# A change to a kernel

A Trainium2 kernel in Tile. Each change is traced through the code before it is run; then its result is given, and at the end why.

## The inputs

From the reference program:

~~~python
D_MODEL = 1024
BATCH = 1
SEQ = 1024
DEPTH = 1
MEM_LEN = 256
EPS = 1e-6
ATTN_HEADS = 8
ATTN_KV_HEADS = 2
ATTN_HEAD_DIM = 64
ATTN_GROUP = ATTN_HEADS // ATTN_KV_HEADS
WINDOW = 128
ATTN_BLOCK = 128
ROPE_THETA = 10000.0
DN_HEADS = 4
DN_HEAD_K = 128
DN_HEAD_V = 128
DN_CONV = 5
DN_CHUNK = 64
N_DIRS = 2
CROSS_HEADS = 4
CROSS_HEAD_DIM = D_MODEL // CROSS_HEADS
D_FF = -(-8 * D_MODEL // (3 * 256)) * 256
ATTN_WIDTH = ATTN_HEADS * ATTN_HEAD_DIM
DN_WIDTH = DN_HEADS * DN_HEAD_V
MIX_WIDTH = ATTN_WIDTH + DN_WIDTH
DN_QKV = DN_HEADS * (2 * DN_HEAD_K + DN_HEAD_V)
IN_SIZES = [ATTN_WIDTH, ATTN_KV_HEADS * ATTN_HEAD_DIM, ATTN_KV_HEADS * ATTN_HEAD_DIM,
            DN_QKV, DN_WIDTH, N_DIRS * DN_HEADS, N_DIRS * DN_HEADS]
IN_COLS = int(np.sum(IN_SIZES))
IN_SPLITS = [int(v) for v in np.cumsum(IN_SIZES)[:-1]]
kernel_name = 'hybrid_swa_gdn_memory_block'
_drawn_inputs = setup_inputs
def setup_inputs(seed: int = 0) -> dict:
    key = jax.random.key(seed)
    ks = jax.random.split(key, 24)
    f32 = jnp.float32
    def dense(k, fan_in, fan_out):
        return jax.random.normal(k, (DEPTH, fan_in, fan_out), f32) * fan_in ** -0.5
    def gain(k, n):
        return 1.0 + 0.02 * jax.random.normal(k, (DEPTH, n), f32)
    x = jax.random.normal(ks[0], (BATCH, SEQ, D_MODEL), f32)
    mem = jax.random.normal(ks[1], (BATCH, MEM_LEN, D_MODEL), f32)
    offsets = jax.random.randint(ks[2], (BATCH, 1), 0, 4096, dtype=jnp.int32)
    positions = jnp.arange(SEQ, dtype=jnp.int32)[None, :] + offsets
    dt = jnp.exp(jax.random.uniform(ks[3], (DEPTH, N_DIRS, DN_HEADS), f32)
                 * (np.log(0.1) - np.log(0.001)) + np.log(0.001))
    return {
        'x': x,
        'mem': mem,
        'positions': positions,
        'g_mix_pre': gain(ks[4], D_MODEL),
        'w_in': dense(ks[5], D_MODEL, IN_COLS),
        'conv_w': jax.random.normal(ks[6], (DEPTH, DN_CONV, DN_QKV), f32) * DN_CONV ** -0.5,
        'a_log': jnp.log(jax.random.uniform(ks[7], (DEPTH, N_DIRS, DN_HEADS), f32, 1.0, 16.0)),
        'dt_bias': dt + jnp.log(-jnp.expm1(-dt)),
        'g_dn_out': gain(ks[8], DN_HEAD_V),
        'attn_sink': 0.5 * jax.random.normal(ks[9], (DEPTH, ATTN_HEADS), f32),
        'w_out': dense(ks[10], MIX_WIDTH, D_MODEL),
        'g_mix_post': gain(ks[11], D_MODEL),
        'g_cross_pre': gain(ks[12], D_MODEL),
        'g_mem': gain(ks[13], D_MODEL),
        'w_cq': dense(ks[14], D_MODEL, D_MODEL),
        'w_ckv': dense(ks[15], D_MODEL, 2 * D_MODEL),
        'w_co': dense(ks[16], D_MODEL, D_MODEL),
        'g_cross_post': gain(ks[17], D_MODEL),
        'g_ffn_pre': gain(ks[18], D_MODEL),
        'w_gate_up': dense(ks[19], D_MODEL, 2 * D_FF),
        'w_down': dense(ks[20], D_FF, D_MODEL),
        'g_ffn_post': gain(ks[21], D_MODEL),
    }
def setup_inputs(seed=0):
    import zlib
    import numpy as np
    out = dict(_drawn_inputs(seed))
    spreads = {}
    factors = {'g_dn_out': 3.718,
     'attn_sink': 8.0,
     'g_mix_post': 3.567,
     'g_cross_pre': 4.563,
     'g_mem': 2.925,
     'g_cross_post': 13.354,
     'g_ffn_pre': 11.726,
     'g_ffn_post': 21.67}
    for name, (base, spread) in spreads.items():
        noise = np.random.default_rng([zlib.crc32(name.encode()), seed]).standard_normal(out[name].shape)
        drawn = base * np.exp(spread * noise) if base else spread * noise
        out[name] = __import__('jax').numpy.asarray(drawn.astype(out[name].dtype))
    for name, factor in factors.items():
        out[name] = (out[name] * factor).astype(out[name].dtype)
    return out
~~~

## The kernel

This version passes the check below. Parts that the changes do not touch are left out, as marked.

~~~python
import math
from contextlib import ExitStack
import numpy as np
import concourse.bass as bass
import concourse.tile as tile
from concourse import mybir
from concourse._compat import with_exitstack
F32 = mybir.dt.float32
F32R = mybir.dt.float32r
I32 = mybir.dt.int32
AF = mybir.ActivationFunctionType
ALU = mybir.AluOpType
AX = mybir.AxisListType
PSUM = bass.MemoryType.PSUM
DRAM = bass.MemoryType.DRAM
P = 128
S = 1024
D = 1024
KT = D // P
NT = S // P
HALF = 512
FF = 2816
EPS = 1e-6
NEG = -1.0e30
AHEAD = 300
ML = 256
EARLY = 4
ORDER_1 = "D0 P0 D1 P1 D2 P2 D3 P3 B0 B1".split()
ORDER_2 = "G0 G1 G2 G3 L0 L1 V A4 A0 A1 W L2 L3 W W A2 A3 W".split()
ORDER_3 = ("M " + "s01 W K " * 5 + "s01 K " * 3 + "s01 V V").split()
_NAMES = ["ident", "mUi", "mLi", "m5", "m6", "band0", "band1", "band2", "mU", "mL", "ones"]
_AT = {n: i * P for i, n in enumerate(_NAMES)}
_ROPE_AT = len(_NAMES) * P
_NCONST = _ROPE_AT + 2
# ... lines 35 to 66 left out
):
# ... lines 68 to 72 left out
        def dump(name, ap):
            pass
    def f32(ap):
        return ap.bitcast(F32)
    def bc(ap, axis, shape):
        return ap.unsqueeze(axis).to_broadcast(list(shape))
    def split(hi, lo, src, scale=None, eng=None):
        if scale is None:
            nc.scalar.copy(hi, src)
            (eng or nc.vector).tensor_tensor(lo, src, f32(hi), ALU.subtract)
        else:
            nc.scalar.activation(hi, src, AF.Identity, scale=scale)
            nc.vector.scalar_tensor_tensor(lo, src, scale, f32(hi), ALU.mult, ALU.subtract)
    def pool(name, bufs, **kw):
        return tc.tile_pool(name=name, bufs=bufs, reuse_waits="tile", **kw)
    cst = ctx.enter_context(pool("cst", 1))
    off = ctx.enter_context(pool("off", 1, side="right"))
    nc.gpsimd.memset(off.tile([P, 8], F32, name="off"), 0.0)
    dram = ctx.enter_context(tc.tile_pool(name="dram", bufs=1, space=DRAM))
    wp = ctx.enter_context(pool("wp", 2))
    def load_w(src, k, n, eng=None, after=None):
        with tc.high_priority(AHEAD):
            raw = wp.tile([P, k, n], F32, tag="wraw", name="wraw")
            with ExitStack() as order_:
                if after:
                    order_.enter_context(tc.issue_after(after.ins))
                nc.sync.dma_start(raw, src.rearrange("(k p) n -> p k n", p=P))
            hi = wp.tile([P, k, n], F32R, tag="whi", name="whi")
            lo = wp.tile([P, k, n], F32R, tag="wlo", name="wlo")
            split(hi, lo, raw, eng=eng)
        return hi, lo
    ident = cst.tile([P, P], F32, name="ident")
    mhalf = cst.tile([P, 16], F32, name="mhalf")
    nc.gpsimd.memset(mhalf, -0.5)
    cols = cst.tile([P, P], F32, name="cols")
# ... lines 108 to 110 left out
    C = sm.tile([P, C1 - C0], F32, name="C")
    mU_r = sm.tile([P, P], F32R, name="mU_r")
    mL_r = sm.tile([P, P], F32R, name="mL_r")
    prm = sm.tile([P, 24], F32, name="prm")
    nega = sm.tile([P, 8], F32, name="nega")
# ... lines 116 to 119 left out
    pcv = ExitStack()
# ... lines 121 to 123 left out
    CE = early.tile([P, 400], F32, name="CE")[:, 0:_NCONST - C1]
    cm = {n: (C[:, a - C0:a - C0 + P] if a < C1 else CE[:, a - C1:a - C1 + P]) for n, a in _AT.items() if n != "ident"}
    rope_f, rope_s = (CE[:, _ROPE_AT - C1 + i:_ROPE_AT - C1 + i + 1] for i in range(2))
    def rstd_of(rs, ss, n, eps):
        w = ss.shape[-1]
        nc.gpsimd.tensor_scalar(rs, ss, n, eps, ALU.mult, ALU.add)
        nc.gpsimd.tensor_tensor(rs, rs, mhalf[:, :w], ALU.pow)
    gain_at = {"cross": 60, "mem": 60 + KT, "ffn": 60 + 2 * KT}
    r0 = 60 + 3 * KT
    def gain(n, k):
        return cols[:, gain_at[n] + k:gain_at[n] + k + 1]
    gdn = cols[:, r0:r0 + 1]
    sink = prm[:, 16:24]
    d_q = dram.tile([512, S], F32, name="d_q")
    d_k = dram.tile([P, S], F32, name="d_k")
    d_v = dram.tile([NT, P, P], F32, name="d_v")
    d_gate = dram.tile([512, S], F32, name="d_gate")
    d_kv = [dram.tile([NT, P, 2, 4, P], F32, name=f"d_kv{g}") for g in range(2)]
    d_pz = [[dram.tile([NT, P, 2, 2, P], F32, name=f"d_pz{g}{d}") for d in range(2)] for g in range(2)]
    d_u = [dram.tile([2, NT, P, P], F32, name=f"d_u{g}") for g in range(2)]
    d_inv = [[dram.tile([2, 2, NT, 4, 32, 32], F32, name=f"d_inv{g}{i}") for i in range(2)] for g in range(2)]
    d_beta = dram.tile([64, P], F32, name="d_beta")
    d_mix = dram.tile([D, S], F32, name="d_mix")
    d_mk = dram.tile([D, ML], F32, name="d_mk")
    d_mv = dram.tile([2, P, D], F32, name="d_mv")
    d_x1 = dram.tile([S, D], F32, name="d_x1")
    d_x2 = dram.tile([S, D], F32, name="d_x2")
# ... lines 151 to 156 left out
    def small():
        return ps.tile([P, 512], F32, tag="ps", name="ps")
    xts = [t1.tile([P, D], F32, tag="xt", name="xt", bufs=6) for _ in range(6)]
    gmix = t1.tile([P, D], F32, tag="gmix", name="gmix", bufs=1)
# ... lines 161 to 167 left out
    for hf in range(2):
        hi = hx.tile([P, KT, HALF], F32R, name=f"hhi{hf}")
        lo = hx.tile([P, KT, HALF], F32R, name=f"hlo{hf}")
        for j in range(4):
            t = 4 * hf + j
            xt = xts[t] if t < 6 else t1.tile([P, D], F32, tag="xt", name="xt", bufs=6)
            if t >= 6:
                nc.sync.dma_start(xt, x[t * P:(t + 1) * P, :])
            junk = t1.tile([P, D], F32, tag="junk", name="junk", bufs=1)
            ss = t1.tile([P, 1], F32, tag="ss", name="ss", bufs=4)
            nc.scalar.activation(junk, xt, AF.Square, accum_out=ss)
            rs = t1.tile([P, 1], F32, tag="rs", name="rs", bufs=4)
# ... lines 180 to 190 left out
    rows = early.tile([P, P], F32, name="rows")
# ... lines 192 to 196 left out
    pt = small()
# ... lines 198 to 208 left out
    def gemm_b(whi, wlo, act, psums, nk=KT):
        for ah, p_ in zip(act, psums):
            for k in range(nk):
                for i, (w, a) in enumerate(((whi, 0), (whi, 1), (wlo, 0))):
                    nc.tensor.matmul(p_, w[:, k, :], ah[a][:, k, :], start=(k == 0 and i == 0),
                                     stop=(k == nk - 1 and i == 2))
    def proj(src_cols, eng=None):
        whi, wlo = load_w(src_cols, KT, P, eng)
        pp = [pg.tile([P, 512], F32, tag="pg", name="pg") for _ in range(2)]
        gemm_b(whi, wlo, hT, pp)
        return pp
# ... lines 220 to 223 left out
    def conv(pp, ci):
        cp = tcv.tile([P, S + 4], F32, tag="cp", name="cp", bufs=2)
        nc.gpsimd.memset(cp[:, 0:2], 0.0)
        nc.gpsimd.memset(cp[:, S + 2:S + 4], 0.0)
        acc = tcv.tile([P, S], F32, tag="acc", name="acc", bufs=3)
# ... lines 229 to 236 left out
    def dcols(i, h):
        return w_in[:, 768 + (4 * i + h) * P:768 + (4 * i + h + 1) * P]
    ws = [load_w(dcols(i, 0), KT, P, after=xload[t]) for i, t in ((1, 1), (0, 3))]
    pps = [[None, None], [None, None]]
    for hf in range(2):
        for i in range(2):
            pps[i][hf] = pg.tile([P, 512], F32, tag="pg", name="pg")
# ... lines 244 to 247 left out
    wab = t1.tile([P, KT, 16], F32, tag="wab", name="wab", bufs=1)
    nc.sync.dma_start(wab, w_in[:, 2816:2832].rearrange("(k p) n -> p k n", p=P))
    wabr = t1.tile([P, KT, P], F32R, tag="wabr", name="wabr", bufs=1)
# ... lines 251 to 253 left out
    abT = t1.tile([32, S], F32, tag="abT", name="abT", bufs=1)
    for hf in range(2):
        pp = pg.tile([P, 512], F32, tag="pg", name="pg")
# ... lines 257 to 261 left out
    pt = small()
# ... lines 263 to 265 left out
    ab = t1.tile([P, NT, 16], F32, tag="ab", name="ab")
# ... lines 267 to 269 left out
    def s64(n):
        return t1.tile([P, NT, 8], F32, tag=n, name=n)
# ... lines 272 to 283 left out
    G = sm.tile([P, 2, 4, NT], F32, name="G")
    beta = sm.tile([P, 2, 4, NT], F32, name="beta")
# ... lines 286 to 292 left out
    ghi = sm.tile([P, 2, 4, NT], F32, name="ghi")
    glo = sm.tile([P, 2, 4, NT], F32, name="glo")
    ghr = t1.tile([P, 2, 4, NT], F32R, tag="ghr", name="ghr")
# ... lines 296 to 298 left out
    pt = small()
    pv = pt[:, 0:192].rearrange("p (s d n) -> p s d n", s=3, d=2)
# ... lines 301 to 304 left out
    EG = sm.tile([P, 3, 2, 4, NT], F32, name="EG")
    pv = pt[:, 0:192].rearrange("p (s d h c) -> p s d h c", s=3, d=2, h=4)
# ... lines 307 to 309 left out
    MAGIC = 12582912.0
# ... lines 311 to 313 left out
    sinT = rt.tile([P, S], F32, name="sinT")
    cosT = rt.tile([P, S], F32, name="cosT")
    for hf in range(2):
        sl = slice(hf * HALF, (hf + 1) * HALF)
        posi = t1.tile([P, HALF], I32, tag="posi", name="posi", bufs=1)
        nc.sync.dma_start(posi, positions[0, sl].partition_broadcast(P))
        ang = t1.tile([P, HALF], F32, tag="ang", name="ang", bufs=1)
        nc.vector.tensor_copy(ang, posi)
        nc.vector.tensor_scalar(ang, ang, rope_f, None, ALU.mult)
        rn = t1.tile([P, HALF], F32, tag="rn", name="rn", bufs=1)
# ... lines 324 to 335 left out
    pt = small()
    nc.tensor.transpose(pt[0:64, 0:P], beta.rearrange("p d h c -> p (d h c)"), ident)
    bT = sm.tile([64, P], F32, name="bT")
    nc.scalar.copy(bT, pt[0:64, 0:P])
    nc.sync.dma_start(d_beta, bT)
    nEG = sm.tile([P, 2, 4, NT], F32, name="nEG")
    nc.vector.tensor_scalar(nEG, EG[:, 0], -1.0, None, ALU.mult)
    dmask = sm.tile([P, 4, 32], F32, name="dmask")
# ... lines 344 to 346 left out
    def together(gens):
        gens = list(gens)
        while gens:
            gens = [g for g in gens if next(g, g) is not g]
    def prep(h, kc, qc, vc):
        g, hh = h // 2, h % 2
        def part(b):
            c4 = slice(4 * b, 4 * b + 4)
            def turned(src):
                p_ = small()
                for j in range(4):
                    o = (4 * b + j) * P
                    nc.tensor.transpose(p_[:, j * P:(j + 1) * P], src[:, o:o + P], ident)
                return p_.rearrange("p (c n) -> p c n", c=4)
            pa = small()
            n = 0
            for d, (mi, ml) in enumerate((("mUi", mL_r), ("mLi", mU_r))):
                for part in (ghi, glo):
                    gm = t2.tile([P, 4, P], F32R, tag="gm", name="gm")
# ... lines 366 to 368 left out
            E = t2.tile([P, 4, P], F32, tag="E", name="E")
            nc.scalar.activation(E, pa.rearrange("p (c n) -> p c n", c=4), AF.Exp)
            kv = t2.tile([P, 4, 4, P], F32, tag="kv", name="kv")
            for src, i, n, e in ((kc, 0, 1.0, EPS), (qc, 3, float(P), P * EPS)):
                yield
                pk = turned(src)
                ss = t2.tile([P, 4], F32, tag="ss4", name="ss4", bufs=4)
                for j in range(4):
                    jk = t2.tile([P, P], F32, tag="jk", name="jk")
                    nc.scalar.activation(jk, pk[:, j, :], AF.Square, accum_out=ss[:, j:j + 1])
                rs = t2.tile([P, 4], F32, tag="rs4", name="rs4", bufs=4)
# ... lines 380 to 390 left out
            for i in (2, 3):
# ... lines 392 to 395 left out
                if i == 2:
                    U = t2.tile([P, 4, P], F32, tag="U", name="U")
                    nc.vector.tensor_tensor(U, p_, E, ALU.mult)
                    nc.sync.dma_start(d_u[g][hh, c4].rearrange("c p n -> p c n"), U)
                else:
                    pc = t2.tile([P, 4, P], F32, tag="pc", name="pc")
                    nc.vector.tensor_tensor(pc, p_, E, ALU.mult)
                    for d, mi in enumerate(("mUi", "mLi")):
                        pm = t2.tile([P, 4, P], F32, tag="pm", name="pm")
# ... lines 405 to 407 left out
    def base_inverse(g):
        V = tb.tile([P, 32, 32], F32, tag="V", name="V", bufs=1)
# ... lines 410 to 413 left out
        bB = tb.tile([P, 32], F32, tag="bB", name="bB", bufs=1)
# ... lines 415 to 417 left out
        A = tb.tile([P, 32, 32], F32, tag="A", name="A", bufs=1)
# ... lines 419 to 423 left out
        tmp = tb.tile([P, 256], F32, tag="tmpb", name="tmpb", bufs=1)
# ... lines 425 to 437 left out
    def levels(h):
        g, hh = h // 2, h % 2
        def blocks(name):
            return tl_.tile([P, NT, 32], F32, tag=name, name=name, bufs=1)
        def fetch(dst, i, d):
            nc.sync.dma_start(dst, d_inv[g][i][d, hh].rearrange("c b r s -> (b r) c s"))
# ... lines 444 to 455 left out
        def part(b):
            c4 = slice(4 * b, 4 * b + 4)
            def wide(name):
                return tl_.tile([P, 4, P], F32, tag=name, name=name, bufs=2)
            L5, L6, D5, D6 = wide("L5"), wide("L6"), wide("D5"), wide("D6")
            Z = [wide("Z0"), wide("Z1")]
# ... lines 462 to 472 left out
            def pair(lt, mv, dd, w):
                yield
                p_ = small()[:, 0:4 * w].rearrange("p (c n) -> p c n", c=4)
                for c in range(4):
                    nc.tensor.matmul(p_[:, c, :], lt[:, c, :], mv[:, c, :], start=True, stop=True)
                bs = tl_.tile([P, 4, 64], F32, tag="bs", name="bs", bufs=2)[:, :, 0:w]
                nc.scalar.copy(bs, p_)
                yield
                p_ = small()[:, 0:4 * w].rearrange("p (c n) -> p c n", c=4)
                for c in range(4):
                    nc.tensor.matmul(p_[:, c, :], dd[:, c, :], bs[:, c, :], start=True, stop=True)
                return p_
            p_ = yield from pair(L5, m5[:, c4, :], D5, 32)
            z5 = tl_.tile([P, 4, 32], F32, tag="z5", name="z5", bufs=2)
# ... lines 487 to 491 left out
            mov6 = tl_.tile([P, 4, 64], F32, tag="mov6", name="mov6", bufs=2)
# ... lines 493 to 502 left out
    def window(n, g):
# ... lines 504 to 508 left out
        kr = tw.tile([P, 384], F32, tag="kr", name="kr", bufs=1)[:, 0:w]
        qr = tw.tile([P, 4, P], F32, tag="qr", name="qr", bufs=1)
# ... lines 511 to 513 left out
        vr = tw.tile([P, 3, 64], F32, tag="vr", name="vr", bufs=1)[:, 0:nb]
        nc.sync.dma_start(vr, d_v[k0:k1, :, 64 * g:64 * g + 64].rearrange("c p e -> p c e"))
        khi = tw.tile([P, 384], F32R, tag="khi", name="khi")[:, 0:w]
        klo = tw.tile([P, 384], F32R, tag="klo", name="klo", bufs=1)[:, 0:w]
        nc.scalar.copy(khi, kr)
        nc.gpsimd.tensor_tensor(klo, kr, f32(khi), ALU.subtract)
        vhi = tw.tile([P, 3, 2, 64], F32R, tag="vhi", name="vhi")[:, 0:nb]
        vlo = tw.tile([P, 3, 2, 64], F32R, tag="vlo", name="vlo")[:, 0:nb]
# ... lines 522 to 524 left out
        qs = tw.tile([P, 4, P], F32R, tag="qs", name="qs")
        nc.scalar.copy(qs, qr)
        nc.gpsimd.tensor_tensor(qs[64:128], qr[64:128], f32(qs[64:128]), ALU.subtract)
        m4 = tw.tile([P, 4], F32, tag="m4", name="m4")
        ssum = tw.tile([P, 4], F32, tag="ssum", name="ssum")
        pr = []
        for hh in range(4):
            pp = pw.tile([P, 512], F32, tag="pw", name="psw")
            for i, kk in enumerate((khi, klo)):
                nc.tensor.matmul(pp[:, 0:w], qs[:, hh, :], kk, start=(i == 0), stop=(i == 1))
            sc = tw.tile([P, 384], F32, tag="sc", name="sc", bufs=8)
# ... lines 536 to 539 left out
        nm = tw.tile([P, 4], F32, tag="nm", name="nm")
# ... lines 541 to 544 left out
        es = tw.tile([P, 4], F32, tag="es", name="es")
# ... lines 546 to 552 left out
        po = pw.tile([P, 4, P], F32, tag="pow", name="pow", bufs=1)
        for j in range(nb):
            pp = pw.tile([P, 512], F32, tag="pw", name="ptw")
            for hh in range(4):
                nc.tensor.transpose(pp[:, hh * P:(hh + 1) * P], pr[hh][:, j * P:(j + 1) * P], ident)
            ph = tw.tile([P, 512], F32R, tag="ph", name="ph")
            pl = tw.tile([P, 512], F32R, tag="pl", name="pl")
# ... lines 560 to 563 left out
        ao = tw.tile([P, 2, P], F32, tag="ao", name="ao", bufs=1)
        nc.scalar.copy(ao[0:64], po[0:64, 0:4:2, :])
        nc.scalar.copy(ao[64:128], po[64:128, 1:4:2, :])
        nc.sync.dma_start(d_mix[g * 256:(g + 1) * 256, tok].rearrange("(k p) t -> p k t", p=P), ao)
    def next_windows():
        for _ in range(2):
            last = wins[-1] if wins else None
            if wins_done[0] < 2 * NT:
                wins.append(window(wins_done[0] % NT, wins_done[0] // NT))
                next(wins[-1])
            wins_done[0] += 1
            if last:
                next(last, None)
    wins, wins_done = [], [0]
    kqv = {0: kqv0}
    def delta_proj(h):
        kqv[h] = kqv.get(h, [])
        for i in (1, 0, 2)[len(kqv[h]):]:
            kqv[h].append(conv(proj(dcols(i, h), nc.gpsimd), 4 * i + h))
    def issue(order, table):
        for o in order:
            table[o[0]](*(int(c) for c in o[1:]))
    issue(ORDER_1, {"D": delta_proj, "P": lambda h: prep(h, *kqv[h]), "B": base_inverse})
    pp_.close()
    pcv.close()
    pss.close()
    pw = p12.enter_context(pool("pw", 2, space=PSUM, side="right"))
    ps = pgs.enter_context(pool("psl", 2, space=PSUM))
    tw = p12.enter_context(pool("tw", 2))
    tl_ = p1.enter_context(pool("tl", 2))
    def attn_proj(ct):
        pp = proj(w_in[:, ct * P:(ct + 1) * P])
        dst = d_q[ct * P:(ct + 1) * P, :] if ct < 4 else d_k
        for hf in range(2):
            sl = slice(hf * HALF, (hf + 1) * HALF)
            rop = trp.tile([P, HALF], F32, tag="rop", name="rop")
            sn = trp.tile([P, HALF], F32, tag="rot", name="sn")
            rot = trp.tile([P, HALF], F32, tag="rot2", name="rot2")
# ... lines 602 to 608 left out
    def value_proj():
        pp = proj(w_in[:, 640:768])
        for hf in range(2):
            vT = trp.tile([P, HALF], F32, tag="rot", name="vT")
            nc.scalar.copy(vT, pp[hf])
            pt = pw.tile([P, 512], F32, tag="pw", name="ptv")
            for j in range(4):
                nc.tensor.transpose(pt[:, j * P:(j + 1) * P], vT[:, j * P:(j + 1) * P], ident)
            vt = trp.tile([P, 4, P], F32, tag="rop", name="vt")
            nc.scalar.copy(vt, pt.rearrange("p (c n) -> p c n", c=4))
            nc.sync.dma_start(d_v[4 * hf:4 * hf + 4].rearrange("c p n -> p c n"), vt)
    def gate_proj(h):
        pp = proj(w_in[:, 2304 + h * P:2304 + (h + 1) * P])
        for hf in range(2):
            gt = trp.tile([P, HALF], F32, tag="rop", name="gt")
            nc.scalar.activation(gt, pp[hf], AF.Silu)
            nc.sync.dma_start(d_gate[h * P:(h + 1) * P, hf * HALF:(hf + 1) * HALF], gt)
    issue(ORDER_2, {"A": attn_proj, "V": value_proj, "G": gate_proj, "L": levels, "W": next_windows})
    dump("d_q", d_q); dump("d_k", d_k); dump("d_gate", d_gate); dump("d_v", d_v)
    p1.close()
    pgs.close()
    p2 = ExitStack()
    pc = p2.enter_context(pool("pc", 5, space=PSUM))
    t3 = p2.enter_context(pool("t3", 2, side="right"))
    def scan(g):
        hs = slice(2 * g, 2 * g + 2)
        QUAD = [P, 2, 2, P]
        DH = [(d, h) for d in range(2) for h in range(2)]
        def tl(name, shape=QUAD, **kw):
            return t3.tile(shape, F32, tag=f"{name}{g}", name=name, **kw)
        def bank():
            return pc.tile(QUAD, F32, tag="pc", name="psc")
        def mm(out, lt, rt):
            for d, h in DH:
                nc.tensor.matmul(out[:, d, h, :], lt[:, d, h, :], rt[:, d, h, :], start=True, stop=True)
        st, first, late = None, [], None
        for step in range(NT):
            last = step == NT - 1
# ... lines 647 to 651 left out
            def eg(i):
                return bc(EG[:, i, :, hs, step], 3, QUAD)
            if step == 0:
                R = kv[:, :, :, 1, :]
            else:
                pk = bank()
                mm(pk, kv[:, :, :, 2, :], st)
                R = kv[:, :, :, 1, :]
                for d, h in DH:
                    nc.vector.scalar_tensor_tensor(R[:, d, h, :], pk[:, d, h, :], nEG[:, d, 2 * g + h, step:step + 1],
                                                   kv[:, d, h, 1, :], ALU.mult, ALU.add)
            yield
            pv = bank()
            mm(pv, pz[:, :, :, 1, :], R)
            if not last:
                vg = tl("vg", bufs=1)
                nc.vector.tensor_tensor(vg, pv, eg(1), ALU.mult)
            vn = tl("vn", bufs=1)
            nc.scalar.copy(vn, pv)
            yield
            S1 = None
            if not last:
                pS = bank()
                mm(pS, kv[:, :, :, 0, :], vg)
                S1 = tl("S")
                if step == 0:
                    nc.vector.tensor_copy(S1, pS)
                else:
                    for d, h in DH:
                        nc.vector.scalar_tensor_tensor(S1[:, d, h, :], st[:, d, h, :], EG[:, 2, d, 2 * g + h, step:step + 1],
                                                       pS[:, d, h, :], ALU.mult, ALU.add)
            yield
            half = step < NT // 2
            o = tl("of", bufs=4) if half else tl("ol")
            po = bank()
            mm(po, pz[:, :, :, 0, :], vn)
            if step == 0:
                nc.scalar.copy(o, po)
            else:
                pq = bank()
                mm(pq, kv[:, :, :, 3, :], st)
                nc.vector.tensor_tensor(o, pq, eg(0), ALU.mult)
                nc.vector.tensor_tensor(o, o, po, ALU.add)
            st = S1
            if late:
                late()
            if half:
                first.append(o)
                yield
                continue
# ... lines 702 to 704 left out
            for d in range(2):
                nc.sync.dma_start(gt[:, d], d_gate[rows_, cs[d] * P:(cs[d] + 1) * P].rearrange("(h p) t -> p h t", p=P))
                eng.tensor_tensor(o[:, d], o[:, d], first[cs[1]][:, 1 - d], ALU.add)
            sq = tl("osq")
            ss = tl("oss", [P, 2, 2])
# ... lines 710 to 712 left out
            rstd_of(rs.rearrange("p d h -> p (d h)"), ss.rearrange("p d h -> p (d h)"), 1.0 / P, EPS)
            eng.tensor_tensor(o, o, bc(rs, 3, QUAD), ALU.mult)
            def late(o=o, sq=sq, gt=gt, cs=cs):
                pt = bank()
                for d, h in DH:
                    nc.tensor.transpose(pt[:, d, h, :], o[:, d, h, :], ident)
                flat = "p d h n -> p (d h n)"
                nc.vector.scalar_tensor_tensor(sq.rearrange(flat), pt.rearrange(flat), gdn, gt.rearrange(flat),
                                               ALU.mult, ALU.mult)
                for d in range(2):
                    nc.sync.dma_start(d_mix[rows_.start + 512:rows_.stop + 512, cs[d] * P:(cs[d] + 1) * P]
                                      .rearrange("(h p) t -> p h t", p=P), sq[:, d])
# ... lines 725 to 727 left out
    mk = p2.enter_context(pool("mk", 1))
    mT = [mk.tile([P, KT, ML], F32R, name=f"mT{i}") for i in range(2)]
    def memory_norm():
        mn = []
        for t in range(2):
            mt = wp.tile([P, D], F32, tag="wraw", name="mt")
            nc.sync.dma_start(mt, mem[t * P:(t + 1) * P, :])
            jk = f32(wp.tile([P, D], F32R, tag="whi", name="mjk"))
            ss = mk.tile([P, 1], F32, tag="mss", name="mss", bufs=2)
            nc.scalar.activation(jk, mt, AF.Square, accum_out=ss)
            rs = mk.tile([P, 1], F32, tag="mrs", name="mrs", bufs=2)
            rstd_of(rs, ss, 1.0 / D, EPS)
            nc.vector.tensor_scalar(mt, mt, rs, None, ALU.mult)
            mn.append(mt)
        for k2 in range(KT // 2):
            pt = pc.tile([P, 2, ML], F32, tag="pc", name="ptm")
            for i in range(2):
                k = 2 * k2 + i
                for j in range(2):
                    nc.tensor.transpose(pt[:, i, j * P:(j + 1) * P], mn[j][:, k * P:(k + 1) * P], ident)
            for i in range(2):
                k = 2 * k2 + i
                split(mT[0][:, k, :], mT[1][:, k, :], pt[:, i], gain("mem", k))
    kv_done = [0, 0]
    def next_keys():
        ct = kv_done[0]
        kv_done[0] += 1
        whi, wlo = load_w(w_ckv[:, ct * P:(ct + 1) * P], KT, P, nc.gpsimd)
        pp = pc.tile([P, 512], F32, tag="pc", name="pck")[:, 0:ML]
        for k in range(KT):
            for i, (w, a) in enumerate(((whi, 0), (whi, 1), (wlo, 0))):
                nc.tensor.matmul(pp, w[:, k, :], mT[a][:, k, :], start=(k == 0 and i == 0), stop=(k == KT - 1 and i == 2))
        cv = mk.tile([P, ML], F32, tag="cv", name="cv", bufs=2)
        nc.scalar.copy(cv, pp)
        nc.sync.dma_start(d_mk[ct * P:(ct + 1) * P, :], cv)
    def next_values():
        ch = kv_done[1]
        kv_done[1] += 1
        pp = [pc.tile([P, 512], F32, tag="pc", name="pcv") for _ in range(2)]
        for kp in range(4):
            whi, wlo = load_w(w_ckv[kp * 256:(kp + 1) * 256, D + ch * 512:D + (ch + 1) * 512], 2, 512)
            for t in range(2):
                for kk in range(2):
                    k = 2 * kp + kk
                    for i, (w, a) in enumerate(((whi, 0), (whi, 1), (wlo, 0))):
                        nc.tensor.matmul(pp[t], mT[a][:, k, t * P:(t + 1) * P], w[:, kk, :], start=(k == 0 and i == 0),
                                         stop=(k == KT - 1 and i == 2))
        for t in range(2):
            vv = mk.tile([P, 512], F32, tag="vv", name="vv", bufs=1)
            nc.scalar.copy(vv, pp[t])
            nc.sync.dma_start(d_mv[t, :, ch * 512:(ch + 1) * 512], vv)
    scans = [scan(g) for g in range(2)]
    def scan_step(pairs):
        for _ in range(4):
            for s_ in pairs:
                next(s_, None)
    issue(ORDER_3, {"s": lambda *gs: scan_step([scans[g] for g in gs]), "W": next_windows, "M": memory_norm,
# ... lines 785 to 787 left out
    dump("d_mix", d_mix)
    p2.close()
    p12.close()
    if stop == 2:
        return
    p3 = ExitStack()
    pg = p3.enter_context(pool("pg3", 4, space=PSUM))
    pn = p3.enter_context(pool("pn3", 2, space=PSUM, side="right"))
    px = p3.enter_context(pool("px3", 2, space=PSUM, side="right"))
    L0 = ExitStack()
    LX = ExitStack()
    opB = LX.enter_context(pool("opB", 1))
    b0, b1, b2 = (f"b{i}" for i in range(3))
    opB_first = [opB.tile([P, KT, HALF], t, tag=n, name=n) for n, t in ((b0, F32R), (b1, F32), (b2, F32R))]
    opB3 = LX.enter_context(pool("opB3", 1))
    opA = LX.enter_context(pool("opA", 1, side="right"))
    places = {"s1": ((opB, b0), (opB3, "b3")), "s2": ((opB, b1), (opB, b2))}
    def operand(pool_, tag):
        if tag in places:
            return [p_.tile([P, KT, HALF], F32R, tag=t, name=t) for p_, t in places[tag]]
        return [pool_.tile([P, KT, HALF], F32R, tag=f"{tag}{i}", name=f"{tag}{i}") for i in range(2)]
    def turn_norm(xn, gname, his, los, pin=False):
        for k in range(KT):
            pt = pn.tile([P, 512], F32, tag="pn", name="ptn")
            for j in range(4):
                t = nc.tensor.transpose(pt[:, j * P:(j + 1) * P], xn[j][:, k * P:(k + 1) * P], ident)
                if pin and k + j == 0:
                    tc.keep_in_program_order(t)
            split(his[:, k, :], los[:, k, :], pt, gain(gname, k))
    def gpost_tile(pool_, g):
        t = pool_.tile([P, D], F32, tag="gpost", name="gpost", bufs=1)
        nc.sync.dma_start(t, g[0].partition_broadcast(P))
        nc.scalar.mul(t, t, math.sqrt(D))
        return t
    XR = 4
    def mid_gemm(tz, act, w, gp, res, dst, hf, between=None):
        zs = [tz.tile([P, D], F32, tag="z", name="z", bufs=4) for _ in range(4)]
        sss = [tz.tile([P, 2], F32, tag="zss", name="zss", bufs=8) for _ in range(4)]
        for ch in range(2):
# ... lines 827 to 829 left out
            pp = [pg.tile([P, 512], F32, tag="pg", name="pmg") for _ in range(4)]
            for kp in range(4):
                whi, wlo = load_w(w[kp * 256:(kp + 1) * 256, cs], 2, 512)
                for t in range(4):
                    tt = slice(t * P, (t + 1) * P)
                    for kk in range(2):
                        k = 2 * kp + kk
                        for i, (w_, a) in enumerate(((whi, 0), (whi, 1), (wlo, 0))):
                            nc.tensor.matmul(pp[t], act[a][:, k, tt], w_[:, kk, :], start=(k == 0 and i == 0),
                                             stop=(k == KT - 1 and i == 2))
# ... lines 840 to 843 left out
        for t in range(4):
            tok = slice(hf * HALF + t * P, hf * HALF + (t + 1) * P)
            z = zs[t]
            xr = tz.tile([P, D], F32, tag="xr", name="xr", bufs=XR)
            nc.sync.dma_start(xr, res[tok, :])
            rs = tz.tile([P, 1], F32, tag="prs", name="prs", bufs=4)
# ... lines 850 to 853 left out
            s2 = tz.tile([P, 1], F32, tag="ps2", name="ps2", bufs=4)
            nc.scalar.activation(xr, z, AF.Square, accum_out=s2)
            r2 = tz.tile([P, 1], F32, tag="pr2", name="pr2", bufs=4)
# ... lines 857 to 862 left out
    kr_ = [kvp.tile([P, KT, ML], F32R, name=f"kr{i}") for i in range(2)]
    vr_ = [kvp.tile([P, 2, D], F32R, name=f"vr{i}") for i in range(2)]
# ... lines 865 to 867 left out
    mxT = [operand(opA, "s0"), [opB_first[0], opB3.tile([P, KT, HALF], F32R, tag="b3", name="b3")]]
    LR = ExitStack()
    raws = [LR.enter_context(pool("raw0", 1, side="right")).tile([P, KT, HALF], F32, name="mraw"), opB_first[1]]
# ... lines 871 to 879 left out
    h2T = [[opB.tile([P, KT, HALF], F32R, tag=b1, name=b1), opB_first[2]]]
# ... lines 881 to 884 left out
    for hl, raw, src in ((kr_, mtp.tile([P, KT, ML], F32, name="mkr"), d_mk.rearrange("(k p) t -> p k t", p=P)),
                         (vr_, mtp.tile([P, 2, D], F32, name="mvr"), d_mv.rearrange("t p n -> p t n"))):
# ... lines 887 to 892 left out
    def cross_q(hf):
        q = operand(opB, ("s1", "s2")[hf])
        for ct in range(KT):
            whi, wlo = load_w(w_cq[:, ct * P:(ct + 1) * P], KT, P, nc.gpsimd)
            pp = [pg.tile([P, 512], F32, tag="pg", name="pcq")]
            gemm_b(whi, wlo, h2T[hf:hf + 1], pp)
            split(q[0][:, ct, :], q[1][:, ct, :], pp[0])
        return q
    def cross_attention(q):
        for h in range(4):
            prs = []
            mxs = tx.tile([P, 4], F32, tag="cmx", name="cmx")
            sums = tx.tile([P, 4], F32, tag="csum", name="csum")
            for tp in range(2):
                pp = px.tile([P, 2, ML], F32, tag="px", name="pcs")
# ... lines 908 to 916 left out
                pr = tx.tile([P, 2, ML], F32, tag="cpr", name="cpr", bufs=4)
# ... lines 918 to 925 left out
            for kt in range(2):
                pt = pn.tile([P, 512], F32, tag="pn", name="pct")
                for t in range(4):
                    nc.tensor.transpose(pt[:, t * P:(t + 1) * P], prs[t // 2][:, t % 2, kt * P:(kt + 1) * P], ident)
                ph = tx.tile([P, 512], F32R, tag="cph", name="cph", bufs=2)
                pl = tx.tile([P, 512], F32R, tag="cpl", name="cpl", bufs=2)
                split(ph, pl, pt)
                pts.append((ph, pl))
            for j in range(2):
                po = px.tile([P, 512], F32, tag="px", name="pco")
# ... lines 936 to 948 left out
    X22 = [opC.tile([P, KT // 2, HALF], F32R, name=f"x22{i}") for i in range(2)]
    L3 = ExitStack()
    tr = L3.enter_context(pool("tr", 1))
    raw = tr.tile([P, KT, HALF], F32, name="xraw")
    tz = L3.enter_context(pool("tz2", 1, side="right"))
    gp = gpost_tile(tz, g_cross_post)
    HK = KT // 2
    def blocks(t):
        return t[:, 0:HK], t[:, HK:KT]
# ... lines 958 to 960 left out
    def turned_k(xn, k):
        pt = pn.tile([P, 512], F32, tag="pn", name="ptn")
        for j in range(4):
            nc.tensor.transpose(pt[:, j * P:(j + 1) * P], xn[j][:, k * P:(k + 1) * P], ident)
        return pt
    for k in range(KT):
        pt = turned_k(xn, k)
# ... lines 968 to 972 left out
    for k in range(HK):
        p0, p1 = turned_k(xn, k), turned_k(xn, k + HK)
        g0, g1 = gain("ffn", k), gain("ffn", k + HK)
        x12, t1, t2_, t3_ = (tr.tile([P, HALF], F32, name=f"r{i}", tag=f"r{i}") for i in range(4))
# ... lines 977 to 987 left out
    NF = FF // P
    NB = NF // 2
    d_a = {n: dram.tile([NB, P, HALF], F32, name=f"d_a{n}") for n in ("11", "12", "22", "s1", "s2", "s3", "s4")}
    d_m1 = dram.tile([2 * EARLY, P, HALF], F32, name="d_m1")
    def product(out_, w, xx, start=True):
        for k in range(HK):
            for i, (a, b_) in enumerate(((0, 0), (0, 1), (1, 0))):
                nc.tensor.matmul(out_, w[a][:, k, :], xx[b_][:, k, :], start=(start and k == 0 and i == 0),
                                 stop=(k == HK - 1 and i == 2), skip_group_check=not start)
    LP = ExitStack()
    te = LP.enter_context(pool("te", 2))
    for e in range(EARLY):
        f = 2 * e
        sg = te.tile([P, 512], F32, tag="sg", name="sg0")
        w, A = [], []
        for i, c0 in enumerate((f * P, FF + f * P)):
            whi, wlo = load_w(w_gate_up[:, c0:c0 + P], KT, P)
            w.append(((whi[:, 0:HK], wlo[:, 0:HK]), (whi[:, HK:], wlo[:, HK:])))
            A.append(pg.tile([P, 512], F32, tag="pg", name="pA0"))
            product(A[i], w[i][0], X11)
            a1 = te.tile([P, 512], F32, tag="m1", name="m1")
# ... lines 1009 to 1020 left out
    def bank(name):
        return pg.tile([P, 512], F32, tag="pg", name=name)
    LA = ExitStack()
    tg = LA.enter_context(pool("tg", 2))
    ws = LA.enter_context(pool("ws", 2, side="right"))
    def pair_weights(c0, early):
        with tc.high_priority(AHEAD):
            raws = []
            for i in range(2):
                raws.append(wp.tile([P, KT, P], F32, tag="wraw", name="wraw"))
                load = nc.sync.dma_start(raws[i], w_gate_up[:, c0 + i * P:c0 + (i + 1) * P].rearrange("(k p) n -> p k n", p=P))
            a_, b_ = raws
            s = [ws.tile([P, HK, P], F32, tag="sr", name="sr", bufs=3) for _ in range(4)]
            hl = {i: [ws.tile([P, HK, P], F32R, tag=f"s{i}{c}", name=f"s{i}{c}") for c in "hl"] for i in (1, 0, 2, 3)}
# ... lines 1035 to 1041 left out
            if not early:
                ahi = wp.tile([P, KT, P], F32R, tag="whi", name="whi")
                alo = wp.tile([P, KT, P], F32R, tag="wlo", name="wlo")
                split(ahi, alo, a_, eng=nc.gpsimd)
                W1 = (ahi[:, 0:HK], alo[:, 0:HK]), (ahi[:, HK:], alo[:, HK:])
            W22 = [tg.tile([P, HK, P], F32R, tag=n, name=n) for n in ("bhi", "blo")]
            split(*W22, b_[:, HK:])
        return W1, W22, [hl[i] for i in range(4)], load
    def quarter(i, act, row, hf, x_, p_):
# ... lines 1051 to 1057 left out
        if x_ is not None:
            up = tg.tile([P, HALF], F32, tag="up", name="up")
# ... lines 1060 to 1064 left out
    def put(stores, after=None):
        for dst, t in stores:
            with ExitStack() as order_:
                if after:
                    order_.enter_context(tc.issue_after(after.ins))
                nc.sync.dma_start(dst, t)
    for f in range(0, NF, 2):
# ... lines 1072 to 1074 left out
        act = {(r, hf): tg.tile([P, HALF], F32, tag=f"act{r}{hf}", name=f"act{r}{hf}", bufs=1)
# ... lines 1076 to 1079 left out
        for i, (W1, W22, (S1, S2, S3, S4), _) in enumerate(wts):
            a1, v, u = (tg.tile([P, 512], F32, tag=n, name=n, bufs=b_) for n, b_ in (("a1", 1), ("v", 2), ("u", 1)))
            A = None
            if early:
                nc.sync.dma_start(a1, d_m1[f + i])
            else:
                A = bank("pA")
                product(A, W1[0], X11)
                nc.scalar.copy(a1, A)
            B_, D_, E_ = (bank(n) for n in ("pB", "pD", "pE"))
# ... lines 1090 to 1096 left out
        for i, (W1, W22, (S1, S2, S3, S4), _) in enumerate(wts):
# ... lines 1098 to 1107 left out
        s1, s2 = (tg.tile([P, HALF], F32, tag="sa", name="sa") for _ in range(2))
# ... lines 1109 to 1111 left out
        s4 = tg.tile([P, HALF], F32, tag="up", name="s4")
# ... lines 1113 to 1120 left out
    LB = ExitStack()
# ... lines 1122 to 1125 left out
    BLOCK = [P, NB, 512]
    b11 = kz.tile(BLOCK, F32, tag="b11", name="b11")
    def weight_part():
        return kz.tile([P, 512], F32R, tag="dhl", name="dhl", bufs=12)
    dhl = [weight_part() for _ in range(2)]
    b12, b21, b22 = (keep.tile(BLOCK, F32, tag=n, name=n) for n in ("b12", "b21", "b22"))
    zz = keep.tile([P, 4, D], F32, name="zz")
    za, zv = (keep.tile([P, 4, 512], F32, name=n) for n in ("za", "zv"))
    sq = keep.tile([P, 2, NT], F32, name="sq")
    groups = [(k, min(2, NB - k)) for k in range(0, NB, 2)]
    def fetch(dst, r, ch, k, n):
        return nc.sync.dma_start(dst[:, k:k + n], wv[:, k:k + n, r, ch * 512:(ch + 1) * 512])
    def block_product(banks, a_name, b_, first=True, last=True, where=None, extra=None, then=None):
        for k0, n in groups:
            with tc.high_priority(AHEAD):
                ar = wp.tile([P, 2, 512], F32, tag="wraw", name="araw")
# ... lines 1142 to 1145 left out
                ah, al = [wp.tile([P, 2, 512], F32R, tag=t, name=t) for t in ("whi", "wlo")]
# ... lines 1147 to 1161 left out
    def ahead(loads):
        def then(k0, n, load):
            for dst, r, ch, i in loads[k0 // 2]:
                with tc.issue_after(load.ins):
                    fetch(dst, r, ch, *groups[i])
        return then
    def sub(o_, a, b_):
        nc.vector.tensor_tensor(o_, a, b_, ALU.subtract)
    def sq_of(src, t, ch):
        jk = tp_.tile([P, 512], F32, tag="jk", name="jk", bufs=1)
        nc.scalar.activation(jk, src, AF.Square, accum_out=sq[:, ch, t:t + 1])
    def residual(t, after=None):
        xr = tp_.tile([P, D], F32, tag="xrf", name="xrf")
        with tc.issue_after((after or late).ins):
            nc.sync.dma_start(xr, d_x2[t * P:(t + 1) * P, :])
        return xr
    def rstd_at(t):
        rs = tp_.tile([P, 1], F32, tag="frs", name="frs")
        nc.gpsimd.tensor_scalar(rs, sq[:, 1, t:t + 1], sq[:, 0, t:t + 1], D * EPS, ALU.add, ALU.add)
        nc.gpsimd.tensor_tensor(rs, rs, mhalf[:, 0:1], ALU.pow)
        return rs
    A = [bank("pdA") for _ in range(4)]
# ... lines 1184 to 1193 left out
    D_ = [bank("pdD") for _ in range(4)]
    def sums(k):
        sub(b12[:, k], b22[:, k], b12[:, k])
        sub(b22[:, k], b22[:, k], b11[:, k])
    block_product(D_, "s4", b22, extra=sums)
    X = [bank("pdX") for _ in range(4)]
# ... lines 1200 to 1207 left out
    def first_half(t):
        xr = residual(t)
        rs = rstd_at(t)
        z = zz[:, t]
        nc.vector.tensor_tensor(z[:, 512:], z[:, 512:], gp[:, 512:], ALU.mult)
        nc.vector.scalar_tensor_tensor(z, z, rs, xr, ALU.mult, ALU.add)
        nc.sync.dma_start(out[t * P:(t + 1) * P, :], z)
    t4h = keep.tile(BLOCK, F32R, tag="b22", name="t4h")
    t4l = kz.tile(BLOCK, F32R, tag="b11", name="t4l")
    def split_t4(k):
        split(t4h[:, k], t4l[:, k], b21[:, k])
        if k in (4, 8):
            first_half(k // 4 - 1)
# ... lines 1221 to 1224 left out
    for t in range(4):
        tt = slice(t * P, (t + 1) * P)
        for k0, n in ((0, 6), (6, 5)):
            with tc.high_priority(AHEAD):
                ar = wp.tile([P, KT, P], F32, tag="wraw", name="atr")[:, 0:n]
                nc.sync.dma_start(ar, d_a["22"][k0:k0 + n, :, tt].rearrange("f p n -> p f n"))
                ah, al = [wp.tile([P, KT, P], F32R, tag=g, name=g)[:, 0:n] for g in ("whi", "wlo")]
# ... lines 1232 to 1250 left out
_INS = ['x', 'mem', 'positions', 'g_mix_pre', 'w_in', 'conv_w', 'a_log', 'dt_bias', 'g_dn_out', 'attn_sink',
        'w_out', 'g_mix_post', 'g_cross_pre', 'g_mem', 'w_cq', 'w_ckv', 'w_co', 'g_cross_post',
        'g_ffn_pre', 'w_gate_up', 'w_down', 'g_ffn_post']
_OUTS = [((1, 1024, 1024), 'float32')]
def kernel(**inputs):
# ... lines 1256 to 1262 left out
    for name in _INS + ['consts']:
        a = host_constants() if name == 'consts' else _np.ascontiguousarray(inputs[name])
        arrays[f"in_{name}_dram"] = a
        args.append(nc.dram_tensor(f"in_{name}_dram", a.shape, _mybir.dt.from_np(a.dtype), kind="ExternalInput").ap())
    for i, (shape, dtype) in enumerate(_OUTS):
        dt = _mybir.dt.from_np(_np.dtype(dtype))
        args.append(nc.dram_tensor(f"out_{i}_dram", shape, dt, kind="ExternalOutput").ap())
# ... lines 1270 to 1275 left out
~~~

## The check

Each version is built for the chip and then run in the instruction-level simulator with its race detector on. The run must end, and the outputs must be finite and agree with the reference within bounds. A version can fail by a data race, a semaphore race, a deadlock, NaN or inf, wrong values, a read of memory that it has not written, or a refusal by the build. The simulator fills memory that was never written with NaN and refuses most reads of bytes that still belong to an earlier tile. Tile gives a tile its slot at its first write; tiles of one tag take their slots in the order in which the code first writes them, while other ready work may be reordered; a deadlock over slots is found when the kernel is built.

## Change 1, to the kernel above

~~~diff
--- before.py
+++ after.py
@@ -27,7 +27,7 @@
 EARLY = 4
 ORDER_1 = "D0 P0 D1 P1 D2 P2 D3 P3 B0 B1".split()
 ORDER_2 = "G0 G1 G2 G3 L0 L1 V A4 A0 A1 W L2 L3 W W A2 A3 W".split()
-ORDER_3 = ("M " + "s01 W K " * 5 + "s01 K " * 3 + "s01 V V").split()
+ORDER_3 = ("M s0 K K A " + "s01 W K " * 5 + "s01 K s01 s01 s1 V V").split()
 _NAMES = ["ident", "mUi", "mLi", "m5", "m6", "band0", "band1", "band2", "mU", "mL", "ones"]
 _AT = {n: i * P for i, n in enumerate(_NAMES)}
 _ROPE_AT = len(_NAMES) * P
@@ -628,16 +628,22 @@
     p1.close()
     pgs.close()
     p2 = ExitStack()
-    pc = p2.enter_context(pool("pc", 5, space=PSUM))
-    t3 = p2.enter_context(pool("t3", 2, side="right"))
+    pcs = [p2.enter_context(pool(f"pc{i}", n, space=PSUM)) for i, n in enumerate((3, 2))]
+    t3s = [p2.enter_context(pool("t30", 2, side="right"))]
+    mk = p2.enter_context(pool("mk", 1, side="right"))
+    t3s.append(p2.enter_context(pool("t31", 2, side="right")))
+    turn = {"all": [0, 1, 0, 1, 0], "first": [0], "n": 0, "of": "first"}
+    def bank(shape, name):
+        of = turn[turn["of"]]
+        i = of[turn["n"] % len(of)]
+        turn["n"] += 1
+        return pcs[i].tile(shape, F32, tag="pc", name=name)
     def scan(g):
         hs = slice(2 * g, 2 * g + 2)
         QUAD = [P, 2, 2, P]
         DH = [(d, h) for d in range(2) for h in range(2)]
         def tl(name, shape=QUAD, **kw):
-            return t3.tile(shape, F32, tag=f"{name}{g}", name=name, **kw)
-        def bank():
-            return pc.tile(QUAD, F32, tag="pc", name="psc")
+            return t3s[g].tile(shape, F32, tag=f"{name}{g}", name=name, **kw)
         def mm(out, lt, rt):
             for d, h in DH:
                 nc.tensor.matmul(out[:, d, h, :], lt[:, d, h, :], rt[:, d, h, :], start=True, stop=True)
@@ -654,14 +660,14 @@
             if step == 0:
                 R = kv[:, :, :, 1, :]
             else:
-                pk = bank()
+                pk = bank(QUAD, "psc")
                 mm(pk, kv[:, :, :, 2, :], st)
                 R = kv[:, :, :, 1, :]
                 for d, h in DH:
                     nc.vector.scalar_tensor_tensor(R[:, d, h, :], pk[:, d, h, :], nEG[:, d, 2 * g + h, step:step + 1],
                                                    kv[:, d, h, 1, :], ALU.mult, ALU.add)
             yield
-            pv = bank()
+            pv = bank(QUAD, "psc")
             mm(pv, pz[:, :, :, 1, :], R)
             if not last:
                 vg = tl("vg", bufs=1)
@@ -671,7 +677,7 @@
             yield
             S1 = None
             if not last:
-                pS = bank()
+                pS = bank(QUAD, "psc")
                 mm(pS, kv[:, :, :, 0, :], vg)
                 S1 = tl("S")
                 if step == 0:
@@ -683,12 +689,12 @@
             yield
             half = step < NT // 2
             o = tl("of", bufs=4) if half else tl("ol")
-            po = bank()
+            po = bank(QUAD, "psc")
             mm(po, pz[:, :, :, 0, :], vn)
             if step == 0:
                 nc.scalar.copy(o, po)
             else:
-                pq = bank()
+                pq = bank(QUAD, "psc")
                 mm(pq, kv[:, :, :, 3, :], st)
                 nc.vector.tensor_tensor(o, pq, eg(0), ALU.mult)
                 nc.vector.tensor_tensor(o, o, po, ALU.add)
@@ -713,7 +719,7 @@
             rstd_of(rs.rearrange("p d h -> p (d h)"), ss.rearrange("p d h -> p (d h)"), 1.0 / P, EPS)
             eng.tensor_tensor(o, o, bc(rs, 3, QUAD), ALU.mult)
             def late(o=o, sq=sq, gt=gt, cs=cs):
-                pt = bank()
+                pt = bank(QUAD, "psc")
                 for d, h in DH:
                     nc.tensor.transpose(pt[:, d, h, :], o[:, d, h, :], ident)
                 flat = "p d h n -> p (d h n)"
@@ -725,7 +731,6 @@
             yield
         late()
         yield
-    mk = p2.enter_context(pool("mk", 1))
     mT = [mk.tile([P, KT, ML], F32R, name=f"mT{i}") for i in range(2)]
     def memory_norm():
         mn = []
@@ -740,7 +745,7 @@
             nc.vector.tensor_scalar(mt, mt, rs, None, ALU.mult)
             mn.append(mt)
         for k2 in range(KT // 2):
-            pt = pc.tile([P, 2, ML], F32, tag="pc", name="ptm")
+            pt = bank([P, 2, ML], "ptm")
             for i in range(2):
                 k = 2 * k2 + i
                 for j in range(2):
@@ -753,7 +758,7 @@
         ct = kv_done[0]
         kv_done[0] += 1
         whi, wlo = load_w(w_ckv[:, ct * P:(ct + 1) * P], KT, P, nc.gpsimd)
-        pp = pc.tile([P, 512], F32, tag="pc", name="pck")[:, 0:ML]
+        pp = bank([P, 512], "pck")[:, 0:ML]
         for k in range(KT):
             for i, (w, a) in enumerate(((whi, 0), (whi, 1), (wlo, 0))):
                 nc.tensor.matmul(pp, w[:, k, :], mT[a][:, k, :], start=(k == 0 and i == 0), stop=(k == KT - 1 and i == 2))
@@ -763,7 +768,7 @@
     def next_values():
         ch = kv_done[1]
         kv_done[1] += 1
-        pp = [pc.tile([P, 512], F32, tag="pc", name="pcv") for _ in range(2)]
+        pp = [bank([P, 512], "pcv") for _ in range(2)]
         for kp in range(4):
             whi, wlo = load_w(w_ckv[kp * 256:(kp + 1) * 256, D + ch * 512:D + (ch + 1) * 512], 2, 512)
             for t in range(2):
@@ -781,7 +786,9 @@
         for _ in range(4):
             for s_ in pairs:
                 next(s_, None)
-    issue(ORDER_3, {"s": lambda *gs: scan_step([scans[g] for g in gs]), "W": next_windows, "M": memory_norm,
+    def all_banks():
+        turn.update(of="all", n=0)
+    issue(ORDER_3, {"A": all_banks, "s": lambda *gs: scan_step([scans[g] for g in gs]), "W": next_windows, "M": memory_norm,
                     "K": next_keys, "V": next_values})
     dump("d_pz", d_pz[0] + d_pz[1])
     dump("d_kv", d_kv)
~~~

### Trace

1. Hunks in order.
 - `ORDER_3`: a lone `s0`, two `K` and a new `A` follow `M`; the tail becomes `s01 K s01 s01 s1 V V`.
 - PSUM pool `pc` (5 bufs) becomes `pc0` (3) and `pc1` (2), both with tag `pc`. SBUF pool `t3` becomes `t30` and `t31`, with `mk` between them on the right side. A dict `turn` and an outer `bank(shape, name)` are added.
 - `tl` uses `t3s[g]`; the inner `bank()` is removed.
 - pk, pv, pS, po, pq and the transpose tile in `late` come from `bank(QUAD, "psc")`.
 - The left-side `mk` is removed. `ptm`, `pck` and `pcv` come from the outer `bank`.
 - `all_banks` is added under "A".

2. Do the scans still run to the end? The old order has 5 + 3 + 1 = 9 `s01`, each giving 4 `next` calls: 36 per generator. In the new order scan 0 gets 1 + 5 + 3 = 9 and scan 1 gets 5 + 3 + 1 = 9, again 36. The printed yields are 4 per step for 8 steps, 32 in all. Call 33 runs the closing `late()` that stores the last part of `d_mix`, and call 34 exhausts the generator, which `next(s_, None)` allows. An unprinted yield would affect both versions alike, since both make 36 calls.

3. Counts of the other letters. `K`: 8 before; 2 + 5 + 1 = 8 now, so `ct` covers 0 to 7 and all of `d_mk` is written. `V`: 2 and 2, so `ch` is 0 and 1. `W`: 5 and 5. With 4 in `ORDER_2` that makes 9 calls and 18 trips: 16 windows, plus trips that advance the last one. `M` still precedes the first `K`, so `mT` is written before `next_keys` reads it. `"A"[1:]` is empty, so `all_banks()` takes no argument, and "A" maps to `all_banks` only in this table; `ORDER_2` has its own "A".

4. Does scan 0 running one step ahead of scan 1 touch shared data? Tags end in `{g}`, and they now lie in separate pools. `st`, `first` and `late` are locals of each generator. The printed arithmetic takes `hs` of `EG` and column `2 * g + h` of `nEG`, which are only read. Source loads and `rows_` are in left-out lines of scan, so their text cannot be checked. The producers of `EG` and `nEG` are issued far earlier. In `first[cs[1]]` each scan reads its own list, whose length depends only on its own step.

5. First phase by hand: `of` is "first", list [0]. `M` takes 4 tiles from `pc0`, in slots 0, 1, 2 and then a reuse of the first. `split` consumes each `ptm` in its own trip, before the next is requested in program order. `s0` at step 0 takes pv, pS and po (no pk, no pq). pv feeds vg and vn, pS feeds S1, po is copied to `o`. Two `K` take one tile each, read by `nc.scalar.copy(cv, pp)`. All sit in three slots, and no reuse needs a reader that comes later in the program.

6. After `A`: n = 0 and list [0, 1, 0, 1, 0]. A middle trip of a scan takes pk, pv, pS, po, pq, mixed with the other scan's tiles. Which tiles stay open over another request? po is open while pq is requested, because `o` adds `po` after reading `pq`. Consecutive picks are 0-1, 1-0, 0-1, 1-0, or 0-0 at the wrap. Only pool 0 ever serves both, and it has 3 slots. The slot pq takes belonged to an earlier tile of its pool, which is never po, since po is still to be read. That earlier tile's readers are already issued.

7. `next_values` holds two tiles over four weight loads. Both are requested together with no other request before the copies. A wrap puts both in `pc0`, two of three; otherwise there is one in each pool. The `late` tile comes after pq and po have been read by the two `tensor_tensor` lines. Is there a cycle between the pools? Each wait for a slot points to accesses earlier in the program, in either pool, so no ring can form. The loads of `wraw`, `whi` and `wlo` keep the tags' first writes in code order: `memory_norm` takes two `wraw` and consumes them in transposes before `K` loads into them.

8. PSUM space: every tile is 512 fp32, 2048 bytes, one bank. Left has 3 + 2 = 5 banks. The right has `pw`: two `pw` slots and `pow` with one, making 3. The total is 8, the chip's count per the Trainium skill's PSUM page. `p1.close()` and `pgs.close()` precede the new pools, as before.

9. Accumulation bits: `mm` uses `start=True, stop=True` for each 128-column slice, so nothing continues after another slice's clear. The K and V groups each own a whole tile, so no other start clears their bits. The PSUM page says the first matmul's clearing covers the whole bank; no second open group lives there.

10. SBUF: are the pools' sums changed? The same `t3` tags are divided between two pools and `mk` is moved from left to right. `mk` holds two `mT` of 8 × 256 × 4 = 8192 bytes, two `cv` of 1024, one `vv` of 2048, and small columns. The total of both sides is equal apart from padding; there is no growth to sum. On the right, p2 opens t30, mk, t31 and closes them in reverse, while `tw` on the left outlives them in `p12`. Closing is last-in first-out on both sides.

11. Does `mk` on the right overwrite live bytes? It lies over regions of pools closed before it. `reuse_waits="tile"` stays in `pool`, so its first writes wait for the old tiles' releases, all from earlier instructions. `opA` and others that later reuse the right side open after `p2.close()`.

12. Name binding: the outer function later has `def bank(name)` returning a `pg` tile. `scan` and `late` now look up the outer name at call time. Which definition do they meet? All scan, memory, key and value calls occur inside `issue(ORDER_3, ...)`, and the redefinition runs after `product` and the EARLY loop. No generator is advanced after that. Later `bank("pA")` and `bank("pdA")` meet the one-argument version. `turn`, `pcs` and `t3s` collide with no printed name. The printed uses of `pc` and `t3` as outer pools are all replaced; left-out lines of scan cannot be checked for them.

13. Operands: no instruction changes its engine or memory. GpSimd is still given only SBUF operands in the printed lines (`rstd_of`). PSUM is read by `nc.scalar` and `nc.vector`, and all tiles from `bank` are written by matmul or transpose before those reads.

14. Weighing: no step leaves a fault. The riskiest new access is pq's first write while po is open, now that the pools have only 3 and 2 slots. The list `[0, 1, 0, 1, 0]` closes it, since a doubled pick falls only on the pool with three. The rebinding of `bank` is closed by its place after the third `issue`. The forecast is that the version should pass.

Verdict before the run: it passes the check (chance of passing: 90 in 100).

### Result

The version passed the check.

## Why change 1 passed

A near version produced NaN or inf:

~~~text
NonfiniteError: d_mix_113 has 32768 nan elements, 25%
~~~

From that version to this one:

~~~diff
--- before.py
+++ after.py
@@ -28,5 +28,5 @@
 ORDER_1 = "D0 P0 D1 P1 D2 P2 D3 P3 B0 B1".split()
 ORDER_2 = "G0 G1 G2 G3 L0 L1 V A4 A0 A1 W L2 L3 W W A2 A3 W".split()
-ORDER_3 = ("M s0 K K A " + "s01 W K " * 5 + "s01 K s01 s1 V V").split()
+ORDER_3 = ("M s0 K K A " + "s01 W K " * 5 + "s01 K s01 s01 s1 V V").split()
 _NAMES = ["ident", "mUi", "mLi", "m5", "m6", "band0", "band1", "band2", "mU", "mL", "ones"]
 _AT = {n: i * P for i, n in enumerate(_NAMES)}
~~~

The easiest place to break is the number of resumptions of each scan. The printed body of `scan` yields 4 times in each of 8 steps, 32 in the loop; one more yield follows the closing `late()`, which runs only on call 33. `scan_step` makes 4 calls per `s` item. In the passing order, `s0`, five `s01` and three more `s01` give scan 0 nine items, and eight `s01` plus `s1` give scan 1 nine: 36 calls each, as before the change.

The near version has one `s01` fewer: 8 items, 32 calls. Both generators stop at the last step's yield, so the final `late()` is never issued and its stores `nc.sync.dma_start(d_mix[...` are missing. `next(s_, None)` gives no sign of this.

Those stores cover two 128-column blocks per row, 256 of 1024 columns. One of the two blocks lies in each 512-column half, which is 25% of that half, and 256 rows of 128 columns make 32768 elements, as the message says. That the message describes a 256-row piece is likely; it does not say so.

The rule comes from the code and Python's generators, and the NaN fill from the stated check: a store after the loop's last yield is issued only if one more `next` is made.

On a chip. No chip run of this version is shown, and a pass in the simulator leaves that open.

The trace in hindsight. Step 2 decided the case: it counted 9 items and 36 calls per generator against 32 printed yields in the loop (the yield after the closing `late()` makes 33, as its call 34 implies), and named call 33 as the one that stores the last part of `d_mix`. The near version's message confirms that count. Step 14 nevertheless named the banks of po and pq as the riskiest access and left the call count out of its weighing.

Step 11 rested partly on left-out pools and on what `reuse_waits="tile"` does. Steps 4 and 12 left open unseen lines of `scan`, including uses of the old `pc` or `t3`. The pass settles these for the simulator. It also shows that 36 calls suffice despite the left-out lines.

To carry over. When a change reorders a schedule string that drives generators, count the `next` calls for each generator against its yields plus the code after the last yield, because nothing at the `next` calls reports a shortage and `next(s_, None)` hides an excess.
